# A change to a kernel

A Trainium2 kernel in raw Bass. Each change is traced through the code before it is run; then its result is given, and at the end why.

## The inputs

From the reference program:

~~~python
D_MODEL = 1024
BATCH = 1
SEQ = 1024
DEPTH = 2
DEC_BATCH = 8
DEC_SEQ = 1
PAST_LEN = 2048
PAGE_SIZE = 128
A_HEADS = 4
A_DK = 128
A_DV = 128
HGRN_CHUNK = 64
B_HEADS = 8
B_KV_HEADS = 2
B_GROUP = B_HEADS // B_KV_HEADS
B_HD = 64
L_CMP = 32
D_CMP = 16
CMP_HID = 64
L_SLC = 64
N_SEL = 16
WINDOW = 512
Q_BLOCK = 128
SEL_FORCE = 1e9
CONV_DIM = D_MODEL
CONV_W = 3
D_FF = 2816
EPS = 1e-6
N_A = (DEPTH + 1) // 2
N_C = DEPTH // 2
AB_MIX = A_HEADS * A_DV + B_HEADS * B_HD
KV_W = 2 * B_KV_HEADS * B_HD
AB_SPLIT = (A_HEADS * A_DK, A_HEADS * A_DK, A_HEADS * A_DV, A_HEADS * A_DV,
            B_HEADS * B_HD, KV_W, KV_W, KV_W, 3 * B_HEADS)
AB_IN = sum(AB_SPLIT)
kernel_name = 'hgrn2_nsa_shortconv_convffn_step'
_drawn_inputs = setup_inputs
def setup_inputs(seed: int = 0) -> dict:
    key = jax.random.key(seed)
    ks = iter(jax.random.split(key, 32))
    def nrm(shape, scale):
        return jax.random.normal(next(ks), shape, jnp.float32) * scale
    def gain(shape):
        return 1.0 + nrm(shape, 0.05)
    n_pages = PAST_LEN // PAGE_SIZE
    n_used = DEC_BATCH * n_pages
    n_pool = (5 * n_used + 3) // 4
    wb = min(WINDOW, PAST_LEN)
    page_table = jax.random.permutation(next(ks), n_pool)[:n_used].reshape(DEC_BATCH, n_pages).astype(jnp.int32)
    return {
        'x_prompt': nrm((BATCH, SEQ, D_MODEL), 1.0),
        'x_sample': nrm((DEC_BATCH, DEC_SEQ, D_MODEL), 1.0),
        'cache_cmp_kv': nrm((n_pool, PAGE_SIZE, N_A, 2, B_KV_HEADS, B_HD), 1.0),
        'cache_slc_kv': nrm((n_pool, PAGE_SIZE, N_A, 2, B_KV_HEADS, B_HD), 1.0),
        'state_win_kv': nrm((N_A, DEC_BATCH, wb, 2, B_KV_HEADS, B_HD), 1.0),
        'state_hgrn': nrm((N_A, DEC_BATCH, A_HEADS, A_DK, A_DV), 0.5),
        'state_sconv': nrm((N_C, DEC_BATCH, CONV_W - 1, CONV_DIM), 1.0),
        'state_ffn': nrm((DEPTH, DEC_BATCH, CONV_W - 1, 2 * D_FF), 1.0),
        'page_table': page_table,
        'norm_mix': gain((DEPTH, D_MODEL)),
        'norm_ffn': gain((DEPTH, D_MODEL)),
        'norm_final': gain((D_MODEL,)),
        'ab_w_in': nrm((N_A, D_MODEL, AB_IN), D_MODEL ** -0.5),
        'ab_w_out': nrm((N_A, AB_MIX, D_MODEL), AB_MIX ** -0.5),
        'hgrn_lb_logits': nrm((N_A + 1, A_HEADS * A_DK), 0.5),
        'hgrn_norm': gain((N_A, A_HEADS * A_DV)),
        'cmp_pe': nrm((N_A, 2, L_CMP, B_HD), 0.5),
        'cmp_w1': nrm((N_A, 2, L_CMP * B_HD, CMP_HID), (L_CMP * B_HD) ** -0.5),
        'cmp_w2': nrm((N_A, 2, CMP_HID, B_HD), CMP_HID ** -0.5),
        'c_w_in': nrm((N_C, D_MODEL, 3 * CONV_DIM), D_MODEL ** -0.5),
        'c_conv': nrm((N_C, CONV_W, CONV_DIM), CONV_W ** -0.5),
        'c_w_out': nrm((N_C, CONV_DIM, D_MODEL), CONV_DIM ** -0.5),
        'ffn_up': nrm((DEPTH, D_MODEL, 2 * D_FF), D_MODEL ** -0.5),
        'ffn_conv': nrm((DEPTH, CONV_W, 2 * D_FF), CONV_W ** -0.5),
        'ffn_down': nrm((DEPTH, D_FF, D_MODEL), D_FF ** -0.5),
    }
def setup_inputs(seed=0):
    import zlib
    import numpy as np
    out = dict(_drawn_inputs(seed))
    spreads = {}
    factors = {}
    for name, (base, spread) in spreads.items():
        noise = np.random.default_rng([zlib.crc32(name.encode()), seed]).standard_normal(out[name].shape)
        drawn = base * np.exp(spread * noise) if base else spread * noise
        out[name] = __import__('jax').numpy.asarray(drawn.astype(out[name].dtype))
    for name, factor in factors.items():
        out[name] = (out[name] * factor).astype(out[name].dtype)
    return out
~~~

## The kernel

This version passes the check below. Parts that the changes do not touch are left out, as marked.

~~~python
from contextlib import ExitStack, contextmanager
import numpy as np
import concourse.bass as bass
from concourse import mybir
F32 = mybir.dt.float32
F16 = mybir.dt.float16
I32 = mybir.dt.int32
ALU = mybir.AluOpType
ACT = mybir.ActivationFunctionType
AX_X = mybir.AxisListType.X
ds = bass.ds
P = 128
D = 1024
KD = D // P
T = 1024
NB = 8
TT = T + NB
NC = T // P
# ... lines 19 to 23 left out
HA = 4
LEV = 7
# ... lines 26 to 41 left out
class Chain:
    def __init__(self, engine, sem):
        self.engine, self.sem, self.base, self.k = engine, sem, 0, 0
# ... lines 45 to 49 left out
    def link(self, instruction):
        self.up(instruction)
        self.settle()
    @contextmanager
    def turns(self, count, per):
        start = self.base + self.k
        with self.engine.Fori(0, count) as i:
            self.base, self.k = i * per + start, 0
            yield i
            assert self.k == per, f"the body raises {self.k} times, not {per}"
        self.base, self.k = start + count * per, 0
def at(i, per, first):
    return first if i is None else i * per + first
HEAD_TILES = 5
HEAD_PS = HEAD_TILES + 1 + 1 + NC + 1
PLAN = {}
PLAN_N = {}
def plan():
    u, w = 2, 0
    for name, tiles, chunks in (
        ("norm0", 1, 0), ("heads", HA * HEAD_PS, HA * HEAD_TILES), ("kv", 12, 6), ("gates", 1, 0),
# ... lines 71 to 83 left out
def program(nc, x, wk8, wdn, small, cst, hmask, s_hgrn, wgate, pages, cmp_t, slc_kt, slc_v, win_kt, win_v, state_win,
            w1, w2, pe_t, csn, bias_w, bias_s, tri, table, table_c, s_ff, w_ff, s_sc, w_sc,
            o_y, o_hgrn_p, o_hgrn_s, o_cmp_p, o_slc_p, o_win_p, o_cmp_s, o_slc_s, o_win_s, o_sc, o_ff):
    with ExitStack() as ctx:
        def sb(name, shape, dt=F32):
            return ctx.enter_context(nc.sbuf_tensor(name, shape, dt))
        def sem(name):
            return ctx.enter_context(nc.semaphore(name))
# ... lines 92 to 94 left out
        R = sb("R", [P, 31900])
        sm = sb("sm", [P, NORMS * KD + 12])
        lb = sb("lb", [P, 5, HA])
# ... lines 98 to 100 left out
        PS = ctx.enter_context(nc.psum_tensor("PS", [P, 8, 512], F32))
# ... lines 102 to 118 left out
        QE = reg(o + 8200, T)
        KE = reg(o + 9224, T)
        VH = reg(o + 10248, NC + 2, P)
        AM = reg(o + 11528, 2, (LEV + 1) * P)
        AT = reg(o + 13576, 2, P)
        KN = reg(o + 13832, 2, P)
        OT = reg(o + 14088, TT)
        S = reg(o + 15120, P)
        EE = reg(o + 15248, NC)
        VMs = reg(o + 11528, NB, P)[0:NB]
        WG = sb("WG", [P, KD, 3 * HB])
        HM = sb("HM", [P, LEV + 1, P])
        KVT = reg(8256, 4, TT)
        VSL, VWN = reg(12384, NC, P), reg(13408, NC, P)
        SNT = reg(14432, 6, P)
        GT = reg(15200, NC + 1, 3 * HB)
# ... lines 135 to 161 left out
        HF = HM[:, :, :].rearrange("p a b -> p (a b)")
# ... lines 163 to 166 left out
        TAB, TABC = reg(15416, T + 640), reg(17080, NC, 64)
# ... lines 168 to 171 left out
        U = [reg(WK + n * WKW, WKW) for n in range(2)]
        Y = [reg(WK + (2 + n) * WKW, TT) for n in range(2)]
        o = WK + 4 * WKW
        FS = reg(o, 2 * KF, 2, NB)
        FW = reg(o + 704, 2 * KF, 3)
        FO = reg(o + 836, 2 * KF, 2 * (NB + 1))
        CSS = reg(o + 1628, KD, 2, NB)
        CSW = reg(o + 1756, KD, 3)
        CO = reg(o + 1780, KD, 2 * (NB + 1))
        SQ = [reg(WK + n * WKW + 2, TT) for n in range(2)]
        FWD = reg(31668, 2 * KF)
        def halves(v):
            return v.bitcast(F16)
        H2 = halves(hT[:, :, :].rearrange("p a b -> p (a b)")).rearrange("p (k s n) -> p k s n", s=2, n=TT)
        Z2 = halves(reg(0, KF * TT)).rearrange("p (k s n) -> p k s n", s=2, n=TT)
        W2H = halves(reg(28852, 2 * WCH)).rearrange("p (w s n) -> p w s n", w=2, s=2)
        HN = reg(0, KD, TT)
        ACC, RS = reg(WK + 2 * WKW, TT), reg(WK + 3 * WKW, TT)
        x_in = [sem(f"x_in{k}") for k in range(KD)]
        c_in = sem("c_in")
        w_in = [sem(f"w_in{n}") for n in range(2)]
        ps_full = sem("ps_full")
        ps_free = [sem(f"ps_free{n}") for n in range(2)]
        sq_here = sem("sq_here")
        acc_here = sem("acc_here")
        h_here = sem("h_here")
        lb_exp = sem("lb_exp")
        lb_sum = sem("lb_sum")
        f_here = sem("f_here")
        k_here = sem("k_here")
        la_here = sem("la_here")
        a_here = sem("a_here")
        diff_here = sem("diff_here")
        exp_here = sem("exp_here")
        g_here = sem("g_here")
        sl_in = sem("sl_in")
        vm_here = sem("vm_here")
        sn_here = sem("sn_here")
        so_here = sem("so_here")
# ... lines 211 to 216 stand in the diff
        s_out = sem("s_out")
        half_used = sem("half_used")
        nat_out = sem("nat_out")
        snat_out = sem("snat_out")
        w1_zero = sem("w1_zero")
        w1_in = sem("w1_in")
        xc_in = [sem(f"xc_in{n}") for n in range(2)]
        xc_sw = [sem(f"xc_sw{n}") for n in range(2)]
        vec_in = sem("vec_in")
        win_in = sem("win_in")
        bias_in = sem("bias_in")
        tri_in = sem("tri_in")
        qb_zero = sem("qb_zero")
        qb_here = sem("qb_here")
        sx_max = sem("sx_max")
        sx_exp = sem("sx_exp")
        pc_here = sem("pc_here")
        kb_in = [sem(f"kb_in{n}") for n in range(2)]
        kb_sw = [sem(f"kb_sw{n}") for n in range(2)]
        kb_used = sem("kb_used")
        vb_in = [sem(f"vb_in{n}") for n in range(2)]
        vb_sw = [sem(f"vb_sw{n}") for n in range(2)]
        vb_used = sem("vb_used")
        rank_done = sem("rank_done")
        sp_here = sem("sp_here")
        win_copied = sem("win_copied")
        tab_in = sem("tab_in")
        sc_full = sem("sc_full")
        sc_free = sem("sc_free")
        mx_here = sem("mx_here")
        ex_here = sem("ex_here")
        rg_here = sem("rg_here")
        t_full = sem("t_full")
        t_free = sem("t_free")
        pv_full = sem("pv_full")
        pv_free = sem("pv_free")
        ob_here = sem("ob_here")
        rd_here = sem("rd_here")
        pw_here = sem("pw_here")
# ... lines 256 to 283 left out
        def bank(u):
            return PS[:, 3 * (u % 2):3 * (u % 2) + 3, :]
        def wide(u):
            return bank(u)[:, :, 0:TW]
# ... lines 288 to 291 left out
        def wait_free(e, u, i=None, per=0):
            e.wait_ge(ps_free[u % 2], at(i, per // 2, u // 2))
        def wait_emptied(e, u, i=None, per=0):
            wait_free(e, u + 2, i, per)
# ... lines 296 to 298 left out
        HP2, HT2 = 2 * HEAD_PS, 2 * HEAD_TILES
# ... lines 300 to 306 left out
        groups = [-(-(i + 1 + min(i + 1, 5) + 1) // 4) for i in range(NC)]
        def blocks(i):
            wide_ones = ([("slc", t, (NC - 1 - i + t) * P) for t in range(i + 1)]
                         + [("win", t, T + (4 - i + t) * P) for t in range(max(0, i - 4), i + 1)])
            return wide_ones[:1] + [("cmp", 0, T + 640)] + wide_ones[1:]
        units = [(i, j, half) for i in range(NC) for j in range(HA) for half in range(2)]
# ... lines 313 to 322 left out
        def spans(i):
            return ((1, slice((NC - 1 - i) * P, T)), (2, slice(T + (4 - min(i, 4)) * P, T + 640)),
# ... lines 325 to 345 left out
        def samples(engine, load, part, signals, turns=(0, NB // 2)):
            with engine.Fori(0, turns[1] - turns[0]) as i:
                for b in range(2):
                    load(engine, part, signals, i + turns[0], b)
# ... lines 350 to 354 left out
        def split_high(act, c, i=None, per=0, width=D):
            n = c % 2
            act.wait_ge(w_in[n], at(i, 8 * per, 16 * ((W_M + c) // 2 + 1)))
            act.activation(W2H[:, n, 0, 0:width], W[:, n, 0:width], ACT.Copy, scale=UNIT).then_inc(wh_here, 1)
# ... lines 359 to 364 left out
        def _(sp):
# ... lines 366 to 369 left out
            sp.dma_start(HM[:, :, :], hmask).then_inc(c_in, 16)
# ... lines 371 to 374 left out
            with sp.Fori(0, HA // 2) as i:
                for hh in range(2):
                    for k in range(HEAD_TILES):
                        w = W_H + hh * HEAD_TILES + k
                        wait_full(sp, U_H + hh * HEAD_PS + k, i, HP2)
# ... lines 380 to 386 left out
            sp.wait_ge(s_out, 16 * (HA + 1))
# ... lines 388 to 394 left out
            sp.wait_ge(mix_here, HA)
# ... lines 396 to 468 left out
            sp.wait_ge(s_out, 16 * 5)
        @block.gpsimd
        def _(pool):
            pool.memset(eps[:, 0:1], EPS).then_inc(ps_free[0], 1)
            pool.memset(eps[:, 1:2], 0.0).then_inc(ps_free[1], 1)
            pool.memset(eps[:, 2:3], 0.0).then_inc(acc_here, 2)
            pool.memset(eps[:, 3:4], 0.0).then_inc(sn_out, 16)
            pool.memset(eps[:, 4:5], 0.0).then_inc(s_out, 16)
# ... lines 477 to 481 left out
            with pool.Fori(0, HA // 2) as i:
                for hh in range(2):
# ... lines 484 to 489 left out
                    wait_emptied(pool, u + 1, i, HP2)
# ... lines 491 to 497 left out
                    pool.wait_ge(s_here, at(i, 2 * (NC + 1), hh * (NC + 1) + 1))
                    pool.tensor_tensor(QE, QE, QT[:, 0:T], ALU.mult)
# ... lines 500 to 503 left out
            pool.wait_ge(mix_here, HA)
            pool.wait_ge(s_out, 16 * (HA + 1))
# ... lines 506 to 516 left out
            for k in range(HA):
# ... lines 518 to 560 left out
        @block.scalar
        def _(act):
            act.wait_ge(lb_sum, 1)
            act.activation(lb[:, 1:3, :], lb[:, 1:3, :], ACT.Exp).then_inc(lb_exp, 1)
            for k in range(KD):
                act.wait_ge(x_in[k], 16)
                act.wait_ge(acc_here, k + 1)
                act.activation(SQ[k % 2], xT[:, k, :], ACT.Square).then_inc(sq_here, 1)
            wait_full(act, U_N0)
            act.activation(three(RS), wide(U_N0), ACT.Sqrt, bias=eps[:, 0:1]).then_inc(ps_free[U_N0 % 2], 1)
            with act.Fori(0, HA // 2) as i:
                for hh in range(2):
                    u = U_H + hh * HEAD_PS
                    h = i * 2 + hh
                    wait_full(act, u, i, HP2)
                    act.activation(three(FT), wide(u), ACT.Sigmoid).then_inc(ps_free[u % 2], 1)
                    act.wait_ge(f_here, at(i, 2, hh + 1))
                    act.activation(AL, FT, ACT.Ln).then_inc(la_here, 1)
                    wait_full(act, u + 1, i, HP2)
                    act.activation(three(QT), wide(u + 1), ACT.Copy).then_inc(ps_free[(u + 1) % 2], 1)
                    act.wait_ge(a_here, at(i, 2 * NC, (hh + 1) * NC))
                    act.activation(QE, AL[:, 0:T], ACT.Exp).then_inc(exp_here, 1)
                    for lev in range(LEV):
                        act.wait_ge(diff_here, at(i, 2 * (LEV + 1), hh * (LEV + 1) + lev + 1))
                        act.activation(G[:, lev, :], G[:, lev, :], ACT.Exp).then_inc(exp_here, 1)
                    act.wait_ge(diff_here, at(i, 2 * (LEV + 1), (hh + 1) * (LEV + 1)))
                    act.activation(KE, KE, ACT.Exp).then_inc(exp_here, 1)
                    wait_full(act, u + 2, i, HP2)
                    act.activation(three(VT), wide(u + 2), ACT.Copy).then_inc(ps_free[u % 2], 1)
                    wait_full(act, u + 3, i, HP2)
                    act.activation(three(mix[:, ds(h, 1), :].rearrange("p a n -> p (a n)")), wide(u + 3), ACT.Sigmoid
                                   ).then_inc(ps_free[(u + 1) % 2], 1)
                    wait_full(act, u + 4, i, HP2)
                    act.activation(three(mix[:, ds(h + HA, 1), :].rearrange("p a n -> p (a n)")), wide(u + 4), ACT.Copy,
                                   scale=HD ** -0.5).then_inc(ps_free[u % 2], 1)
                    wait_full(act, u + 5, i, HP2)
                    v = bank(u + 5)
                    for n in range(2):
                        act.activation(VH[:, 4 * n:4 * n + 4, :], v[:, n, :].rearrange("p (a b) -> p a b", b=P), ACT.Copy)
                    act.activation(VH[0:NB, NC:NC + 2, :], v[0:NB, 2, 0:2 * P].rearrange("p (a b) -> p a b", b=P),
# ... lines 601 to 609 stand in the diff
                    act.activation(G[:, 2, :], bank(u + 15)[:, 0:2, :].rearrange("p a b -> p (a b)"), ACT.Sqrt, bias=eps[:, 0:1])
                    act.activation(G[:, 3, 0:NB], bank(u + 15)[:, 2, 0:NB], ACT.Sqrt,
                                   bias=eps[:, 0:1]).then_inc(ps_free[(u + 1) % 2], 1)
            act.wait_ge(sn_out, 16 * (HA + 1))
            kv_out = (o_cmp_p[:, 0], o_cmp_p[:, 1], o_slc_p[:, 0], o_slc_p[:, 1], o_win_p[:, 0], o_win_p[:, 1])
            kv_out_s = (o_cmp_s[:, 0], o_cmp_s[:, 1], o_slc_s[:, 0], o_slc_s[:, 1], o_win_s[:, WIN - 1, 0],
                        o_win_s[:, WIN - 1, 1])
            held = (KVT[:, 0, :], KVT[:, 1, :], KVT[:, 2, :], VX, KVT[:, 3, :], VX)
            turned = (NAT[:, 0], NAT[:, 1], NAT[:, 2], VSL.rearrange("p a b -> p (a b)"), NAT[:, 3],
                      VWN.rearrange("p a b -> p (a b)"))
            def hold(n):
                wait_full(act, kv_tile[n])
                act.activation(three(held[n]), wide(kv_tile[n]), ACT.Copy).then_inc(ps_free[kv_tile[n] % 2], 1)
            def turn(n):
                u = kv_turn[n]
                wait_full(act, u)
                act.activation(turned[n], bank(u)[:, 0:2, :].rearrange("p a b -> p (a b)"), ACT.Copy)
                act.activation(SNT[0:NB, n, :], bank(u)[0:NB, 2, 0:P], ACT.Copy).then_inc(ps_free[u % 2], 1)
                wait_emptied(act, u)
                rows = turned[n].rearrange("p (c d) -> p c d", d=P)
                if n >= 4:
                    rows = rows[:, NC - WIN // P:]
                act.dma_start(kv_out[n].rearrange("(c p) d -> p c d", p=P), rows).then_inc(nat_out, 16)
                act.dma_start(kv_out_s[n], SNT[0:NB, n, :]).then_inc(snat_out, 16)
            hold(0)
            act.wait_ge(mix_here, HA)
            for n in range(1, 6):
                hold(n)
                turn(n - 1)
            turn(5)
            wait_full(act, U_G)
            act.activation(GT[:, 0:NC, :].rearrange("p a b -> p (a b)"), bank(U_G)[:, 0, 0:NC * 24], ACT.Sigmoid)
            act.activation(GT[0:NB, NC, :], bank(U_G)[0:NB, 0, NC * 24:(NC + 1) * 24], ACT.Sigmoid
                           ).then_inc(ps_free[U_G % 2], 1)
            def squeeze(n, u, i, per, cols):
                hid = bank(u)
                wait_full(act, u, i, per)
                if i is None:
                    act.activation(PB, hid[:, 2, 0:2], ACT.Copy).then_inc(pb_here, 1)
                    act.wait_ge(pb_here, 1)
                act.activation(HID[:, 0, 0:cols], hid[:, 0, 0:cols], ACT.Silu, bias=PB[:, 0:1])
                act.activation(HID[:, 1, 0:cols], hid[:, 1, 0:cols], ACT.Silu, bias=PB[:, 1:2]).then_inc(ps_free[u % 2], 1)
                wait_full(act, u + 1, i, per)
                kv = bank(u + 1)
                act.activation(KC[:, ds(n, 1), 0:cols], kv[:, 0:1, 0:cols], ACT.Copy)
                act.activation(VC[0:cols, ds(n, 1), :], kv[0:cols, 1:2, 0:P], ACT.Copy).then_inc(ps_free[(u + 1) % 2], 1)
# ... lines 656 to 687 left out
            def heads_out(pair):
                i, j = pair // HA, pair % HA
                act.wait_ge(pv_full, 2 * pair + 2)
                act.activation(mix[:, HA + j, i * P:(i + 1) * P], PS[:, 6 + pair % 2, 0:P], ACT.Copy).then_inc(pv_free, 1)
            def second(n, i, j, half):
                for g in range(groups[i]):
                    m = len(blocks(i)[4 * g:4 * g + 4])
                    act.wait_ge(t_full, group_at[n] + g + 1)
                    act.activation(PT[:, half, 4 * g * P:(4 * g + m) * P], PS[:, 4 + (group_at[n] + g) % 2, 0:m * P], ACT.Copy
# ... lines 697 to 704 left out
            act.wait_ge(pv_free, HA * NC)
            for k in range(HA, 2 * HA):
                act.activation(H2[:, k, 0, :], mix[:, k, :], ACT.Copy).then_inc(mix_hb, 1)
# ... lines 708 to 710 left out
            def after_norm(norm):
                u = PLAN[f"norm{norm}"][0]
                wait_full(act, u)
                act.activation(three(RS), wide(u), ACT.Sqrt, bias=eps[:, 0:1]).then_inc(ps_free[u % 2], 1)
                if norm < 4:
                    for k in range(KD):
                        act.wait_ge(t_here, KD * (norm - 1) + k + 1)
                        act.activation(H2[:, k, 0, :], HN[:, k, :], ACT.Copy).then_inc(hi_here, 1)
# ... lines 719 to 744 left out
            def ffn_up(name, tiles, pairs):
                u, c = PLAN[name][0], STEP[name]
                def turn(i, widths):
                    for p in range(2):
                        for n in range(2):
# ... lines 750 to 755 left out
                            act.activation(three(U[n][:, 2:2 + TT]), wide(t), ACT.Copy, scale=1 / UNIT).then_inc(u_here, 1)
                            act.activation(three(Y[n]), wide(t), ACT.Copy, scale=FWD[:, ds(i * 4 + k, 1)]
                                           ).then_inc(ps_free[t % 2], 1)
# ... lines 759 to 761 left out
                        act.activation(Z2[:, ds(i * 2 + p, 1), 0, :], Y[0].unsqueeze(1), ACT.Copy).then_inc(zhi_here, 1)
# ... lines 763 to 765 left out
            def last_tap(n, sent):
                act.wait_ge(up_in, 16 * sent)
                act.activation(FWD, FW[:, :, 2], ACT.Copy, scale=1 / UNIT).then_inc(fwd_here, 1)
# ... lines 769 to 772 left out
            down_squares("down0", 2, 2 * KF, 0)
            u, c = PLAN["conv_in"][0], STEP["conv_in"]
            with act.Fori(0, KD // 2) as i:
                for n in range(2):
                    v = u + 3 * n
                    wait_full(act, v, i, 6)
                    split_high(act, c + 3 * n + 2, i, 6)
                    act.wait_ge(u_here, at(i, 2, 2 * KF + n))
                    act.activation(three(Y[0]), wide(v), ACT.Copy, scale=1 / UNIT).then_inc(ps_free[v % 2], 1)
                    wait_full(act, v + 1, i, 6)
                    split_high(act, c + 3 * n + 3, i, 6)
                    wait_full(act, v + 2, i, 6)
                    split_high(act, c + 3 * n + 4, i, 6)
                    wait_emptied(act, v + 2, i, 6)
                    act.activation(Z2[:, ds(i * 2 + n, 1), 0, :], Y[1].unsqueeze(1), ACT.Copy).then_inc(cy_hi, 1)
            stage_squares("conv_out", 3, 2 * KF + KD)
            last_tap(2, 6)
            ffn_up("up1", 2 * KF + KD, KF)
            down_squares("down1", 4, 4 * KF + KD, KD, last=True)
        @block.vector
        def _(dve):
            own = Chain(dve, dve_done)
            dve.memset(ACC, 0.0).then_inc(dve_done, 1)
            own.k += 1
            dve.wait_ge(c_in, 16 * 5)
            lg = sm[:, NORMS * KD:NORMS * KD + 8].rearrange("p (a h) -> p a h", a=2)
            own.link(dve.tensor_tensor(lb[:, 0, :], lg[:, 0, :], lg[:, 1, :], ALU.max))
            dve.tensor_tensor(lb[:, 1, :], lg[:, 0, :], lb[:, 0, :], ALU.subtract)
            dve.tensor_tensor(lb[:, 2, :], lg[:, 1, :], lb[:, 0, :], ALU.subtract).then_inc(lb_sum, 1)
            dve.wait_ge(lb_exp, 1)
            own.link(dve.tensor_tensor(lb[:, 0, :], lb[:, 1, :], lb[:, 2, :], ALU.add))
            own.link(dve.reciprocal(lb[:, 0, :], lb[:, 0, :]))
            own.link(dve.tensor_tensor(lb[:, 3, :], lb[:, 1, :], lb[:, 0, :], ALU.mult))
            own.link(dve.tensor_scalar(lb[:, 4, :], lb[:, 3, :], -1.0, 1.0, ALU.mult, ALU.add))
            for k in range(KD):
                dve.wait_ge(sq_here, k + 1)
                dve.wait_ge(acc_here, k + 2)
                dve.tensor_tensor(ACC, ACC, SQ[k % 2], ALU.add).then_inc(acc_here, 1)
            wait_emptied(dve, U_N0)
            own.link(dve.reciprocal(RS, RS))
# ... lines 813 to 819 stand in the diff
                    wait_emptied(dve, u, i, HP2)
                    dve.tensor_scalar(FT, FT, lb[:, 4, ds(h, 1)], lb[:, 3, ds(h, 1)], ALU.mult, ALU.add
                                      ).then_inc(f_here, 1)
                    dve.wait_ge(la_here, at(i, 2, hh + 1))
                    for c in range(NC):
                        a = AL[:, c * P:(c + 1) * P]
                        dve.tensor_tensor_scan(a, ones, a, 0.0, ALU.mult, ALU.add).then_inc(a_here, 1)
                    dve.wait_ge(a_here, at(i, 2 * NC, (hh + 1) * NC))
                    for lev in range(LEV):
                        m = 1 << lev
                        a = AL[:, 0:T].rearrange("p (n t m) -> p n t m", t=2, m=m)
                        g = G[:, lev, :].rearrange("p (n t m) -> p n t m", t=2, m=m)
                        mid = a[:, :, 0, m - 1:m].to_broadcast([P, T // (2 * m), m])
                        dve.tensor_tensor(g[:, :, 0, :], mid, a[:, :, 0, :], ALU.subtract)
                        dve.tensor_tensor(g[:, :, 1, :], a[:, :, 1, :], mid, ALU.subtract).then_inc(diff_here, 1)
                    a = AL[:, 0:T].rearrange("p (n m) -> p n m", m=P)
                    dve.tensor_tensor(KE.rearrange("p (n m) -> p n m", m=P), a[:, :, P - 1:P].to_broadcast([P, NC, P]),
                                      a, ALU.subtract).then_inc(diff_here, 1)
                    dve.wait_ge(exp_here, at(i, 2 * (LEV + 2), hh * (LEV + 2) + 1))
                    dve.tensor_copy(EE.unsqueeze(2), QE.rearrange("p (n m) -> p n m", m=P)[:, :, P - 1:P]
                                    ).then_inc(s_here, 1)
                    wait_emptied(dve, u + 5, i, HP2)
                    dve.tensor_tensor(VMs, VH[0:NB, NC:NC + 1, :].to_broadcast([NB, NB, P]),
                                      ident[0:NB, 0:NB].unsqueeze(2).to_broadcast([NB, NB, P]), ALU.mult
                                      ).then_inc(vm_here, 1)
                    wait_full(dve, u + 6, i, HP2)
                    dve.wait_ge(sl_in, at(i, 32, 16 * (hh + 1)))
                    dve.wait_ge(sn_out, at(i, 32, 16 * (hh + 1)))
                    ps = bank(u + 6)
                    for b in range(NB):
                        ins = dve.scalar_tensor_tensor(SN[:, b, :], SL[:, b, :], FT[:, T + b:T + b + 1],
                                                       ps[:, b // 4, (b % 4) * P:(b % 4 + 1) * P], ALU.mult, ALU.add)
# ... lines 852 to 875 stand in the diff
                    gain = sm[:, ds(h + (NORMS * KD + 8), 1)]
                    own.up(dve.scalar_tensor_tensor(OT[:, 0:T], OT[:, 0:T], gain, G[:, 2, :], ALU.mult, ALU.mult))
                    own.link(dve.scalar_tensor_tensor(OT[:, T:TT], OT[:, T:TT], gain, G[:, 3, 0:NB], ALU.mult, ALU.mult))
                    m = mix[:, ds(h, 1), :].rearrange("p a n -> p (a n)")
                    dve.tensor_tensor(m, m, OT, ALU.mult).then_inc(mix_here, 1)
            dve.wait_ge(w1_in, 16 * 6)
            for k in range(2):
                own.up(dve.tensor_scalar(PEB[:, k, :], W1[:, k, 0, :], PE_T[:, k, 0:1], None, ALU.mult))
            for r in range(1, CMP):
                own.settle()
                for k in range(2):
                    ins = dve.scalar_tensor_tensor(PEB[:, k, :], W1[:, k, r, :], PE_T[:, k, r:r + 1], PEB[:, k, :],
                                                   ALU.mult, ALU.add)
                    if r < CMP - 1:
                        own.up(ins)
                    else:
                        ins.then_inc(peb_here, 1)
            wait_full(dve, U_S - 1)
            dve.wait_ge(qb_zero, 1)
            qf = QB.rearrange("p b c -> p (b c)")
            for half in range(2):
                rows = slice(64 * half, 64 * half + 64)
                for j in range(HA):
                    ins = dve.tensor_copy(qf[rows, j + 4 * half:j + 4 * half + 72 * (NB - 1) + 1:72],
                                          mix[rows, HA + j, T:TT])
            ins.then_inc(qb_here, 1)
            wait_full(dve, U_S)
            ps = bank(U_S)
            dve.tensor_tensor(G24, ps[0:64, 1, 0:24], H24, ALU.mult)
            dve.tensor_tensor(PC[:, 0:NCS], ps[0:64, 0, 0:NCS], BC, ALU.add).then_inc(ps_free[U_S % 2], 1)
            wait_emptied(dve, U_S)
            own.link(dve.tensor_reduce(GS, G24.rearrange("p (h c) -> p c h", c=3), AX_X, ALU.add))
            dve.tensor_reduce(NM[:, 0:1], PC[:, 0:NCS], AX_X, ALU.max, negate=True).then_inc(sx_max, 1)
            wait_full(dve, U_S + 1)
            ps = bank(U_S + 1)
            dve.wait_ge(vec_in, 32)
            dve.tensor_tensor(SW[:, 0:WIN], ps[0:64, 0, :], BW[:, 0:WIN], ALU.add)
            dve.tensor_tensor(SW[:, WIN:WIN + 1], ps[0:64, 1, 0:1], BW[:, WIN:WIN + 1], ALU.add
                              ).then_inc(ps_free[(U_S + 1) % 2], 1)
            wait_emptied(dve, U_S + 1)
            dve.tensor_reduce(NM[:, 2:3], SW, AX_X, ALU.max, negate=True).then_inc(sx_max, 1)
            dve.wait_ge(sx_exp, 1)
            own.link(dve.reciprocal(RI[:, 0:1], DS[:, 0:1]))
# ... lines 919 to 922 left out
            dve.tensor_copy(IT[0:NCS], bank(U_S + 2)[0:NCS, 0, 0:64]).then_inc(ps_free[U_S % 2], 1)
            dve.wait_ge(sx_exp, 2)
            own.link(dve.reciprocal(RI[:, 2:3], DS[:, 2:3]))
            dve.tensor_scalar(SW, SW, RI[:, 2:3], GS[:, 2:3], ALU.mult, ALU.mult).then_inc(sw_here, 1)
            wait_full(dve, U_S + 3)
            ps = bank(U_S + 3)
            dve.tensor_copy(SCO, ps[0:64, 0, 0:NBLK])
            dve.tensor_copy(PCT[0:NCS], ps[0:NCS, 1, 0:64]).then_inc(ps_free[(U_S + 3) % 2], 1)
            wait_emptied(dve, U_S + 3)
            own.link(dve.memset(SCO[:, 0:1], 1e9))
            own.link(dve.memset(SCO[:, NBLK - 2:NBLK], 1e9))
# ... lines 934 to 937 left out
            own.link(dve.tensor_tensor(TB, other, mine, ALU.is_equal))
            own.link(dve.tensor_tensor(TB, TB, TRI, ALU.mult))
            own.link(dve.tensor_tensor(TA, TA, TB, ALU.add))
            own.link(dve.tensor_reduce(RANK, TA, AX_X, ALU.add))
# ... lines 942 to 945 left out
            own.link(dve.tensor_tensor(sb3, sb3, SELB[:, 0:NBLK - 1].unsqueeze(2).to_broadcast([64, NBLK - 1, 64]), ALU.add))
            wait_full(dve, U_S + 5)
            d, e = bank(U_S + 4), bank(U_S + 5)
            flat = "p a b -> p (a b)"
            dve.tensor_tensor(SX[:, PAST:PAST + 1], d[0:64, 2, 0:1], SB[:, PAST:PAST + 1], ALU.add)
            dve.tensor_tensor(SX[:, 0:1024], d[0:64, 0:2, :].rearrange(flat), SB[:, 0:1024], ALU.add
                              ).then_inc(ps_free[U_S % 2], 1)
            dve.tensor_tensor(SX[:, 1024:PAST], e[0:64, 0:2, :].rearrange(flat), SB[:, 1024:PAST], ALU.add
                              ).then_inc(ps_free[(U_S + 1) % 2], 1)
            wait_emptied(dve, U_S + 4)
            wait_emptied(dve, U_S + 5)
            dve.tensor_reduce(NM[:, 1:2], SX, AX_X, ALU.max, negate=True).then_inc(sx_max, 1)
            dve.wait_ge(sx_exp, 3)
            own.link(dve.reciprocal(RI[:, 1:2], DS[:, 1:2]))
            own.link(dve.tensor_scalar(SX, SX, RI[:, 1:2], GS[:, 1:2], ALU.mult, ALU.mult))
# ... lines 961 to 964 left out
            ps = bank(U_S + 6)
            dve.tensor_copy(PTS.rearrange(flat), ps[:, 0:2, :].rearrange(flat))
            dve.tensor_copy(PTW.rearrange(flat), ps[:, 2, 0:256])
            dve.tensor_copy(PN.rearrange(flat), ps[0:NB, 2, 256:384]).then_inc(ps_free[U_S % 2], 1)
            wait_full(dve, U_S + 7)
            own.link(dve.tensor_reduce(OB, bank(U_S + 7)[:, 0, 0:320].rearrange("p (a c) -> p c a", c=64), AX_X, ALU.add))
            ob = OB.rearrange("p (b h) -> p h b", h=HB)
            dve.tensor_copy(mix[0:64, HA:2 * HA, T:TT], ob[0:64, 0:HA, :])
            dve.tensor_copy(mix[64:128, HA:2 * HA, T:TT], ob[64:128, HA:2 * HA, :]).then_inc(ps_free[(U_S + 7) % 2], 1)
# ... lines 974 to 977 left out
            psf = PS[:, :, :].rearrange(flat)
            dve.wait_ge(tab_in, 32)
            def first(n, i, j, half):
# ... lines 981 to 983 left out
                for c, cols in spans(i):
                    tab = TABC[:, i, 0:NCP] if c == 0 else TAB[:, cols]
                    ins = dve.scalar_tensor_tensor(SS[:, n % 3, cols], tab, NSL[:, j + 4 * half:j + 4 * half + 1],
                                                   psf[:, cols], ALU.mult, ALU.add)
                ins.then_inc(sc_free, 1)
                dve.wait_ge(sc_free, n + 1)
                for c, cols in spans(i):
                    ins = dve.tensor_reduce(NG[:, n % 3, c:c + 1], SS[:, n % 3, cols], AX_X, ALU.max, negate=True)
# ... lines 992 to 1018 left out
            dve.wait_ge(mix_a, HA)
            for k in range(HA, 2 * HA):
                dve.wait_ge(mix_hb, k - HA + 1)
                dve.tensor_tensor(H2[:, k, 1, :], mix[:, k, :], H2[:, k, 0, :], ALU.subtract).then_inc(mix_b, 1)
            def add_tile(u, k, n, norm, i):
                wait_full(dve, u + n, i, 2)
                t = xT[:, ds(k, 1), :].rearrange("p a (n m) -> p (a n) m", n=TN)
                dve.scalar_tensor_tensor(t, wide(u + n), 1 / UNIT, t, ALU.mult, ALU.add).then_inc(ps_free[(u + n) % 2], 1)
                dve.wait_ge(sq_here, at(i, 2, KD * norm + n + 1))
                dve.wait_ge(acc_here, at(i, 2, KD * norm + n + 2))
                dve.tensor_tensor(ACC, ACC, SQ[n], ALU.add).then_inc(acc_here, 1)
            def normed(norm):
                wait_emptied(dve, PLAN[f"norm{norm}"][0])
                own.link(dve.reciprocal(RS, RS))
# ... lines 1033 to 1040 left out
            def residual(name, norm):
                u, c = PLAN[name][0], STEP[name]
                own.link(dve.memset(ACC, 0.0))
# ... lines 1044 to 1048 left out
            def down_residual(name, norm, last=False):
                u, c = PLAN[name][0], STEP[name]
                own.link(dve.memset(ACC, 0.0))
# ... lines 1052 to 1061 left out
            def taps(y, row, old, weight, last=None):
                own.up(dve.scalar_tensor_tensor(y[:, 0:T], row[:, 1:1 + T], weight(1), y[:, 0:T], ALU.mult, ALU.add))
                own.link(dve.scalar_tensor_tensor(y[:, T:TT], old(1), weight(1), y[:, T:TT], ALU.mult, ALU.add))
                own.up(dve.scalar_tensor_tensor(y[:, 0:T], row[:, 0:T], weight(0), y[:, 0:T], ALU.mult, ALU.add))
                ins = dve.scalar_tensor_tensor(y[:, T:TT], old(0), weight(0), y[:, T:TT], ALU.mult, ALU.add)
                if last is None:
                    own.link(ins)
                else:
                    ins.then_inc(last, 1)
            def ffn_up(name, tiles, pairs):
# ... lines 1072 to 1083 left out
                with own.turns(KF // 2 - 1, 14) as i:
# ... lines 1085 to 1091 left out
            with own.turns(KD // 2, 8) as i:
                for n in range(2):
# ... lines 1094 to 1104 left out
                    dve.tensor_scalar(Y[1], U[n][:, 2:2 + TT], CSW[:, ds(t, 1), 2], None, ALU.mult
                                      ).then_inc(ps_free[(v + 1) % 2], 1)
# ... lines 1107 to 1111 left out
                    dve.scalar_tensor_tensor(three(Y[1]), wide(v + 2), 1 / UNIT, three(Y[1]), ALU.mult, ALU.mult
                                             ).then_inc(ps_free[v % 2], 1)
# ... lines 1114 to 1119 left out
        def _(pe):
# ... lines 1121 to 1136 left out
                ins.then_inc(ps_full, 1)
            norm(U_N0, 0)
            pe.wait_ge(h_here, KD)
            with pe.Fori(0, HA // 2) as i:
                for hh in range(2):
                    u = U_H + hh * HEAD_PS
                    for k in range(HEAD_TILES):
                        tile(u + k, W_H + hh * HEAD_TILES + k, hT, i, HP2, HT2)
                    wait_free(pe, u + 5, i, HP2)
                    wait_emptied(pe, u + 2, i, HP2)
                    pe.wait_ge(k_here, at(i, 2, hh + 1))
                    ps = bank(u + 5)
                    for c in range(NC):
                        pe.transpose(ps[:, c // 4, (c % 4) * P:(c % 4 + 1) * P], VT[:, c * P:(c + 1) * P], ident)
                    pe.transpose(ps[0:NB, 2, 0:P], VT[:, T:TT], ident)
                    pe.transpose(ps[0:NB, 2, P:2 * P], KT[:, T:TT], ident).then_inc(ps_full, 1)
                    wait_free(pe, u + 6, i, HP2)
                    pe.wait_ge(vm_here, at(i, 2, hh + 1))
                    pss = bank(u + 6)
                    for n in range(2):
                        ins = pe.matmul(pss[:, n, :], VH[0:NB, NC + 1, :], VMs[:, 4 * n:4 * n + 4, :],
                                        start=True, stop=True)
                    ins.then_inc(ps_full, 1)
                    def att(c):
                        uc = u + 7 + c
                        wait_free(pe, uc, i, HP2)
                        ps = bank(uc)
                        tok = slice(c * P, (c + 1) * P)
                        pe.matmul(ps[:, 0, 0:P], KT[:, tok], QT[:, tok], start=True, stop=True)
                        for lev in range(LEV):
                            n = lev + 1
                            pe.matmul(ps[:, n // 4, (n % 4) * P:(n % 4 + 1) * P], G[:, lev, tok], G[:, lev, tok],
                                      start=True, stop=True)
                        pe.transpose(ps[:, 2, 0:P], KE[:, tok], ident).then_inc(ps_full, 1)
                    pe.wait_ge(g_here, at(i, 2 * (LEV + 1), (hh + 1) * (LEV + 1)))
                    att(0)
                    pe.wait_ge(sn_here, at(i, 2, hh + 1))
                    for b in range(NB):
                        ins = pe.matmul(pss[:, 2, b:b + 1], SN[:, b, :], QT[:, T + b:T + b + 1], start=True, stop=True)
                    ins.then_inc(so_here, 1)
# ... lines 1177 to 1190 stand in the diff
                    ps = bank(u + 15)
                    for n in range(2):
                        pe.matmul(ps[:, n, :], mean_v, G[:, 0, n * 512:(n + 1) * 512], start=True, stop=True)
                    pe.matmul(ps[:, 2, 0:NB], mean_v, G[:, 1, 0:NB], start=True, stop=True).then_inc(ps_full, 1)
            held = (KVT[:, 0, :], KVT[:, 1, :], KVT[:, 2, :], VX, KVT[:, 3, :], VX)
            def turn(n):
                u = kv_turn[n]
                wait_free(pe, u)
                wait_emptied(pe, kv_tile[n])
                ps = bank(u)
                for c in range(NC):
                    pe.transpose(ps[:, c // 4, (c % 4) * P:(c % 4 + 1) * P], held[n][:, c * P:(c + 1) * P], ident)
                pe.transpose(ps[0:NB, 2, 0:P], held[n][:, T:TT], ident).then_inc(ps_full, 1)
            tile(kv_tile[0], W_KV, hT)
            for n in range(1, 6):
                tile(kv_tile[n], W_KV + n, hT)
                turn(n - 1)
            turn(5)
            wait_free(pe, U_G)
            for c in range(NC + 1):
                tok = slice(c * P, min((c + 1) * P, TT))
                for k in range(KD):
                    ins = pe.matmul(bank(U_G)[0:min(P, TT - c * P), 0, c * 24:(c + 1) * 24], hT[:, k, tok], WG[:, k, :],
                                    start=(k == 0), stop=(k == KD - 1))
            ins.then_inc(ps_full, 1)
            def squeeze(u, i, per, cols, source):
                wait_free(pe, u, i, per)
                ps = bank(u)
                for k in range(2):
                    for r in range(CMP):
                        ins = pe.matmul(ps[:, k, 0:cols], W1[:, k, r, :], source(k, r), start=(r == 0), stop=(r == CMP - 1))
                if i is None:
                    pe.wait_ge(peb_here, 2)
                    for k in range(2):
                        ins = pe.matmul(ps[:, 2, k:k + 1], PEB[:, k, :], ones[:, 0:1], start=True, stop=True)
                ins.then_inc(ps_full, 1)
                wait_free(pe, u + 1, i, per)
                wait_emptied(pe, u, i, per)
                kv = bank(u + 1)
# ... lines 1230 to 1243 left out
            ps = bank(U_S)
            pe.matmul(ps[0:64, 1, 0:24], B8T, GT[0:NB, NC, :], start=True, stop=True)
# ... lines 1246 to 1250 left out
            ps = bank(U_S + 1)
# ... lines 1252 to 1259 left out
            pe.matmul(bank(U_S + 2)[0:NCS, 0, 0:64], PC[:, 0:NCS], SAME, start=True, stop=True).then_inc(ps_full, 1)
            wait_free(pe, U_S + 3)
            ps = bank(U_S + 3)
# ... lines 1263 to 1268 left out
            d, e = bank(U_S + 4), bank(U_S + 5)
# ... lines 1270 to 1283 left out
            ps = bank(U_S + 6)
# ... lines 1285 to 1294 left out
            ps = bank(U_S + 7)
# ... lines 1296 to 1311 left out
            def first(n, i, j, half):
                rows = slice(64 * half, 64 * half + 64)
                q = mix[rows, HA + j, i * P:(i + 1) * P]
                psf = PS[:, :, :].rearrange("p a b -> p (a b)")
# ... lines 1316 to 1325 left out
            def second(n, i, j, half):
                bl = blocks(i)
                rows = slice(64 * half, 64 * half + 64)
                def values(g):
# ... lines 1330 to 1332 left out
                    for b, (kind, t, _) in enumerate(bl[4 * g:4 * g + 4]):
# ... lines 1334 to 1338 left out
                        ins = pe.matmul(PS[rows, 6 + n // 2 % 2, 0:P], v, p, start=(g == b == 0),
# ... lines 1340 to 1342 left out
                for g in range(groups[i]):
                    if group_at[n] + g >= 2:
                        pe.wait_ge(t_free, group_at[n] + g - 1)
                    for b, (kind, _, c) in enumerate(bl[4 * g:4 * g + 4]):
                        m = NCP if kind == "cmp" else P
                        ins = pe.transpose(PS[0:m, 4 + (group_at[n] + g) % 2, b * P:(b + 1) * P],
# ... lines 1349 to 1356 left out
            pe.wait_ge(pv_free, HA * NC)
# ... lines 1358 to 1391 left out
            stage("mix_out", H2, lambda f: pe.wait_ge(*((mix_a, f + 1) if f < HA else (mix_b, f - HA + 1))))
# ... lines 1393 to 1402 left out
def kernel(**inputs):
# ... lines 1404 to 1414 left out
    pair = [np.concatenate([j * HD + r(HD), (j + HA) * HD + r(HD)]) for j in range(HA)]
    chunks = []
    for h in range(HA):
        chunks += [columns(ab, off + h * P + r(P)) for off in (512, 0, 1024, 1536)] + [columns(ab, 2048 + pair[h])]
    chunks += [columns(ab, 2560 + n * P + r(P)) for n in range(6)]
    mixed = np.concatenate([r(HA * P)] + [HA * P + p for p in pair])
# ... lines 1421 to 1443 left out
    csn[0:64, 0:64] = row[:, None] // HA == row[None] // HA
# ... lines 1445 to 1461 left out
    dist_c = (r(NC) * P)[None, :, None] + r(P)[:, None, None] - (r(64) * STRIDE + CMP - 1)[None, None]
# ... lines 1463 to 1481 left out
    made = {
        "o_y": (P, KD, TT), "o_hgrn_p": (HA, P, P), "o_hgrn_s": (NB, HA, P, P), "o_cmp_p": (T, 2, P), "o_slc_p": (T, 2, P),
# ... lines 1484 to 1510 left out
~~~

## The check

Each version is built for the chip and then run in the instruction-level simulator with its race detector on. The run must end, and the outputs must be finite and agree with the reference within bounds. A version can fail by a data race, a semaphore race, a deadlock, NaN or inf, wrong values, a read of memory that it has not written, or a refusal by the build. The simulator fills memory that was never written with NaN and refuses most reads of bytes that still belong to an earlier tile.

## Change 1, to the kernel above

~~~diff
--- before.py
+++ after.py
@@ -211,6 +211,7 @@
         at_here = sem("at_here")
         oc_here = sem("oc_here")
         s_here = sem("s_here")
+        ot_here = sem("ot_here")
         ot_sq = sem("ot_sq")
         mix_here = sem("mix_here")
         sn_out = sem("sn_out")
@@ -601,9 +602,13 @@
                                    ACT.Copy).then_inc(ps_free[(u + 1) % 2], 1)
                     act.wait_ge(sn_here, at(i, 2, hh + 1))
                     act.dma_start(o_hgrn_s[:, ds(h, 1)].rearrange("b a k v -> k (b a) v"), SN).then_inc(sn_out, 16)
+                    for c in range(NC):
+                        act.wait_ge(oc_here, at(i, 2 * NC, hh * NC + c + 1))
+                        act.activation(OT[:, c * P:(c + 1) * P], PS[:, 6, 0:P], ACT.Copy).then_inc(ot_here, 1)
                     act.wait_ge(s_here, at(i, 2 * (NC + 1), (hh + 1) * (NC + 1)))
                     act.dma_start(o_hgrn_p[ds(h, 1)].rearrange("a k v -> k a v"), S.unsqueeze(1)).then_inc(s_out, 16)
                     wait_emptied(act, u + 14, i, HP2)
+                    act.wait_ge(ot_here, at(i, 2 * NC, (hh + 1) * NC))
                     act.activation(G[:, 0, 0:T], OT[:, 0:T], ACT.Square)
                     act.activation(G[:, 1, 0:NB], OT[:, T:TT], ACT.Square).then_inc(ot_sq, 1)
                     wait_full(act, u + 15, i, HP2)
@@ -813,7 +818,7 @@
             for k in range(KD):
                 dve.scalar_tensor_tensor(hT[:, k, :], xT[:, k, :], sm[:, k:k + 1], RS, ALU.mult, ALU.mult
                                          ).then_inc(h_here, 1)
-            with own.turns(HA // 2, 2 * 11) as i:
+            with own.turns(HA // 2, 2 * 3) as i:
                 for hh in range(2):
                     u = U_H + hh * HEAD_PS
                     h = i * 2 + hh
@@ -852,24 +857,30 @@
                     ins.then_inc(sn_here, 1)
                     dve.wait_ge(so_here, at(i, 2, hh + 1))
                     dve.tensor_copy(OT[:, T:TT], ps[:, 2, 0:NB]).then_inc(ps_free[u % 2], 1)
+                    def state(c):
+                        new = PS[:, 7, 0:P]
+                        dve.wait_ge(oc_here, at(i, 2 * NC, hh * NC + c + 1))
+                        if c == 0:
+                            dve.wait_ge(s_out, at(i, 32, 16 * (hh + 1)))
+                            dve.tensor_copy(S, new).then_inc(s_here, 1)
+                        else:
+                            dve.wait_ge(s_here, at(i, 2 * (NC + 1), hh * (NC + 1) + c + 1))
+                            dve.scalar_tensor_tensor(S, S, EE[:, c:c + 1], new, ALU.mult, ALU.add).then_inc(s_here, 1)
                     for c in range(NC):
                         uc = u + 7 + c
                         ps = bank(uc)
                         wait_full(dve, uc, i, HP2)
                         am = AM[:, c % 2, :]
-                        own.link(dve.tensor_tensor(am, ps[:, 0:2, :].rearrange("p a b -> p (a b)"),
-                                                   HM[:, :, :].rearrange("p a b -> p (a b)"), ALU.mult))
-                        dve.tensor_reduce(AT[:, c % 2, :], am.rearrange("p (l t) -> p t l", t=P), AX_X, ALU.add)
-                        dve.tensor_copy(KN[:, c % 2, :], ps[:, 2, 0:P]).then_inc(at_here, 1)
-                        dve.wait_ge(oc_here, at(i, 2 * NC, hh * NC + c + 1))
-                        if c == 0:
-                            dve.wait_ge(s_out, at(i, 32, 16 * (hh + 1)))
-                            dve.tensor_copy(S, ps[:, 2, 2 * P:3 * P]).then_inc(s_here, 1)
-                        else:
-                            dve.wait_ge(s_here, at(i, 2 * (NC + 1), hh * (NC + 1) + c + 1))
-                            dve.scalar_tensor_tensor(S, S, EE[:, c:c + 1], ps[:, 2, 2 * P:3 * P], ALU.mult, ALU.add
-                                                     ).then_inc(s_here, 1)
-                        dve.tensor_copy(OT[:, c * P:(c + 1) * P], ps[:, 2, P:2 * P]).then_inc(ps_free[uc % 2], 1)
+                        dve.tensor_copy(KN[:, c % 2, :], ps[:, 2, 0:P])
+                        dve.tensor_tensor(am, ps[:, 0:2, :].rearrange("p a b -> p (a b)"),
+                                          HM[:, :, :].rearrange("p a b -> p (a b)"), ALU.mult
+                                          ).then_inc(ps_free[uc % 2], 1)
+                        wait_emptied(dve, uc, i, HP2)
+                        dve.tensor_reduce(AT[:, c % 2, :], am.rearrange("p (l t) -> p t l", t=P), AX_X, ALU.add
+                                          ).then_inc(at_here, 1)
+                        if c:
+                            state(c - 1)
+                    state(NC - 1)
                     wait_emptied(dve, u + 15, i, HP2)
                     dve.reciprocal(G[:, 2, :], G[:, 2, :])
                     own.link(dve.reciprocal(G[:, 3, 0:NB], G[:, 3, 0:NB]))
@@ -1177,14 +1188,16 @@
                     for c in range(NC):
                         if c + 1 < NC:
                             att(c + 1)
-                        ps = bank(u + 7 + c)
+                        out = PS[:, 6, 0:P]
                         tok = slice(c * P, (c + 1) * P)
                         pe.wait_ge(at_here, at(i, 2 * NC, hh * NC + c + 1))
-                        pe.matmul(ps[:, 2, P:2 * P], VH[:, c, :], AT[:, c % 2, :], start=True, stop=(c == 0))
+                        if c:
+                            pe.wait_ge(ot_here, at(i, 2 * NC, hh * NC + c))
+                        pe.matmul(out, VH[:, c, :], AT[:, c % 2, :], start=True, stop=(c == 0))
                         if c:
                             pe.wait_ge(s_here, at(i, 2 * (NC + 1), hh * (NC + 1) + c + 1))
-                            pe.matmul(ps[:, 2, P:2 * P], S, QE[:, tok], start=False, stop=True)
-                        pe.matmul(ps[:, 2, 2 * P:3 * P], KN[:, c % 2, :], VH[:, c, :], start=True, stop=True
+                            pe.matmul(out, S, QE[:, tok], start=False, stop=True)
+                        pe.matmul(PS[:, 7, 0:P], KN[:, c % 2, :], VH[:, c, :], start=True, stop=True
                                   ).then_inc(oc_here, 1)
                     wait_free(pe, u + 15, i, HP2)
                     pe.wait_ge(ot_sq, at(i, 2, hh + 1))
~~~

### Trace

1. The diff, in order.
 - It adds semaphore `ot_here`.
 - ACT, per head: eight waits on `oc_here`, each followed by a copy of `PS[:, 6, 0:P]` into `OT` that raises `ot_here`. A wait on all eight precedes the squares.
 - DVE turn constant: `2 * 11` becomes `2 * 3`.
 - DVE chunk loop: order becomes KN copy, mask multiply (raises `ps_free[uc % 2]`), `wait_emptied`, reduce (raises `at_here`), then `state(c - 1)`. `state(NC - 1)` follows the loop. State now reads `PS[:, 7, 0:P]`, and the DVE copy into `OT` is gone.
 - PE chunk loop: output goes to bank 6 and the state product to bank 7, with an `ot_here` wait for c > 0.

2. Turn constant. `turns` asserts `self.k == per`. The old body had 8 links in the chunk loop plus `G[:, 3]` reciprocal, one `up` and one `link`, so 11 per head. Now 3 per head remain, 6 per trip, which equals `2 * 3`. The assertion holds.

3. Banks. `bank(u)` covers banks 0-2 or 3-5, so 6 and 7 are outside it. `PS` is [P, 8, 512], so each index is legal. The printed other users of 6 and 7 are attention's, `PS[:, 6 + pair % 2, 0:P]` and `PS[rows, 6 + n // 2 % 2, 0:P]`, after the heads. Does attention's first write follow the last head's readers? PE passes `ot_sq` of the last head, which ACT raises after all copies and after `s_here` 9 per head. Both readers are finished by then.

4. Bank 6, within a head. PE at c waits `ot_here >= hh*8 + c`. For c=1 that is 1, the copy of chunk 0; for c=4, copies 0-3; for c=7, copies 0-6. ACT's copy c waits `oc_here >= hh*8 + c + 1`, raised by the last matmul of chunk c. Matmuls complete in program order, as the Trainium skill's TensorE page states, so both output matmuls have landed. PE's next bank 6 write waits for that copy, so no bank conflict exists there.

5. Bank 6 at c=0 has no `ot_here` wait. Can head 1 overwrite head 0's chunk 7 before ACT reads it? PE passed `ot_sq >= 1` in head 0, and ACT raises it after `ot_here >= 8`. Across a loop trip, i=1 hh=0, the previous wait was `ot_sq >= 2`, behind `ot_here >= 16`. The order holds.

6. Bank 7. Chunk c's KN matmul overwrites what `state(c - 1)` reads. PE waits `s_here >= hh*9 + c + 1`. The EE copy gives 1, state(0) gives 2, state(c-1) gives c+1. At c=1 the wait is 2; at c=7 it is 8. At c=0 of the next head, ACT's wait for 9 per head precedes `ot_sq`, so state(7) has ended. DVE reads bank 7 while PE may write bank 6 for chunk c's first product: distinct banks, and ACT on bank 6 is likewise distinct.

7. Accumulation. The output group is `start=True` then `start=False` in bank 6, with nothing else started in that bank between. The KN matmul's start clears only bank 7, per the Trainium skill's PSUM page. For c=0, one matmul suffices.

8. S. `state(c)` writes S after `oc_here >= hh*8 + c + 1`, so after chunk c's read of S. Chunk c+1 reads S after `s_here` c+2. `state(0)` keeps the `s_out` wait for the outgoing DMA. The multiply by `EE[:, c:c+1]` waits for the prior state, whose count also covers the EE copy. Each head's state goes out after `s_here` reaches 9 per head. All ordered.

9. Early release of `uc`. The multiply raises `ps_free`, following the KN copy on DVE; DVE's queue is strict FIFO, and the mark sits on the later instruction of the two. Both reads of the three banks are then over. Nothing else of `uc` is read later, since outputs moved to 6 and 7. There is still one increment per uc, so counts remain.

10. The removed link guarded multiply against reduce. Its replacement is `wait_emptied(dve, uc, ...)`. Could another engine's increment meet it? Take uc = u+7 with u odd: the even semaphore must hold (u+9)//2. PE wrote u+7 only after `wait_free` saw (u+7)//2, including ACT's release of u+5. The missing increment is DVE's own, and u+9's cannot come before it. Reduce therefore reads a finished `am`.

11. Slot reuse of AM, AT and KN, by parity. Before iteration c writes slot c % 2, iteration c-1 ran `state(c - 2)`, which waits `oc_here` c-1 in the head. That implies PE has used AT and KN of chunk c-2, and by `at_here` that the reduce of c-2 is over. For c=1, c-1=0 runs no state; slot 1 was last used in the previous head's chunk 7, which `state(7)` covered. At c=0, VMs overlays slot 0; PE finished reading it before `wait_full(dve, u + 6)` passed. KN at `at_here`: its copy precedes the reduce on DVE.

12. Deadlock question. DVE at c waits for att(c), then for chunk c-1's `oc_here`. PE issues att(c) before chunk c-1's products, and att(c) needs only the release of uc-2, made at iteration c-2. Chunk c-1 needs reduce c-1, state(c-2) and ACT copy c-2, all earlier. At the tail, state(7) needs chunk 7, which needs reduce 7, state(6) and copy 6. ACT's loop needs only `oc_here`, after `sn_here`, which PE and DVE reach independently; att(0..7) needs no ACT release past u+5. No cycle.

13. OT. ACT writes columns 0 to 1023; DVE still writes T to TT before its release of u+6, which `wait_emptied(act, u + 14)` covers. ACT's squares wait `ot_here` 8 per head. DVE's gain pass waits for u+15's release, later than those. Next head's ACT copy follows the new `at_here`, issued on DVE after the old read of OT in `m * OT`. No overlap stays unordered.

14. G, QE, QT, VH reuse. ACT's squares overwrite G levels 0 and 1 after u+14 is full, hence after att(7). In the next head, ACT's writes of QT, QE and VH follow its own wait for chunk 7's `oc_here`. Pool's K and some of SP's load waits are in left-out lines; the printed order keeps PE's last reads ahead of `f_here` of the next head.

15. Legality. ACT and DVE may read fp32 PSUM; DVE's state step has one PSUM tensor input, and the multiply one. Copy adds no table function outside the sets. One semaphore is added; the total cannot be formed from the printed lines.

16. Weighing. The riskiest accesses are the first products of a new head in banks 6 and 7, with no direct wait. They are closed by PE's `ot_sq` wait, behind ACT's `ot_here` and `s_here` waits. A left-out dependence on the old release point is the remaining risk; the forecast is a pass.

Verdict before the run: it passes the check (chance of passing: 88 in 100).

### Result

The version passed the check.

## Why change 1 passed

A near version failed with a data race:

~~~text
PsumBankConflict: PSUM bank conflict (core 0): DVE READ(PS) and the earlier Activation READ(PS) both use PSUM bank 6, partitions 0-31, and nothing orders them: the earlier instruction is Activation instruction #30 and engine DVE is only synchronized with Activation instructions through #28.
Prior Instruction I-2686 : ACT Activation wait:S[oc_here]>=R[Activation_tmp_2617] out=[dt.float32@R_set+29504:[[31900, 128], [1, 128]]] in=[dt.float32@PS_set+3072:[[4096, 128], [1, 128]], 0, 1, 0] func=ActivationFunctionType.Copy  update:S[ot_here]++1
[cut]
~~~

From that version to this one:

~~~diff
--- before.py
+++ after.py
@@ -605,5 +605,5 @@
                     for c in range(NC):
                         act.wait_ge(oc_here, at(i, 2 * NC, hh * NC + c + 1))
-                        act.activation(OT[:, c * P:(c + 1) * P], PS[:, 6 + c % 2, 0:P], ACT.Copy).then_inc(ot_here, 1)
+                        act.activation(OT[:, c * P:(c + 1) * P], PS[:, 6, 0:P], ACT.Copy).then_inc(ot_here, 1)
                     act.wait_ge(s_here, at(i, 2 * (NC + 1), (hh + 1) * (NC + 1)))
                     act.dma_start(o_hgrn_p[ds(h, 1)].rearrange("a k v -> k a v"), S.unsqueeze(1)).then_inc(s_out, 16)
@@ -859,5 +859,5 @@
                     dve.tensor_copy(OT[:, T:TT], ps[:, 2, 0:NB]).then_inc(ps_free[u % 2], 1)
                     def state(c):
-                        new = PS[:, 6 + c % 2, P:2 * P]
+                        new = PS[:, 7, 0:P]
                         dve.wait_ge(oc_here, at(i, 2 * NC, hh * NC + c + 1))
                         if c == 0:
@@ -1189,14 +1189,14 @@
                         if c + 1 < NC:
                             att(c + 1)
-                        ps = PS[:, 6 + c % 2, :]
+                        out = PS[:, 6, 0:P]
                         tok = slice(c * P, (c + 1) * P)
                         pe.wait_ge(at_here, at(i, 2 * NC, hh * NC + c + 1))
-                        if c >= 2:
-                            pe.wait_ge(ot_here, at(i, 2 * NC, hh * NC + c - 1))
-                        pe.matmul(ps[:, 0:P], VH[:, c, :], AT[:, c % 2, :], start=True, stop=(c == 0))
+                        if c:
+                            pe.wait_ge(ot_here, at(i, 2 * NC, hh * NC + c))
+                        pe.matmul(out, VH[:, c, :], AT[:, c % 2, :], start=True, stop=(c == 0))
                         if c:
                             pe.wait_ge(s_here, at(i, 2 * (NC + 1), hh * (NC + 1) + c + 1))
-                            pe.matmul(ps[:, 0:P], S, QE[:, tok], start=False, stop=True)
-                        pe.matmul(ps[:, P:2 * P], KN[:, c % 2, :], VH[:, c, :], start=True, stop=True
+                            pe.matmul(out, S, QE[:, tok], start=False, stop=True)
+                        pe.matmul(PS[:, 7, 0:P], KN[:, c % 2, :], VH[:, c, :], start=True, stop=True
                                   ).then_inc(oc_here, 1)
                     wait_free(pe, u + 15, i, HP2)
~~~

The change moves two PSUM readers apart from their chunk bank: ACT now copies the output of each chunk while DVE reads the state product. Both start from the same `oc_here` increment, so nothing orders the two reads of one chunk against each other. What keeps this right is the bank choice: ACT reads `PS[:, 6, 0:P]` and DVE reads `new = PS[:, 7, 0:P]`.

The near version put both results of a chunk in `PS[:, 6 + c % 2, :]`, the output at columns `0:P` and the state product at `P:2 * P`. Its message names a DVE read and an Activation read of bank 6, the latter the copy that raises `ot_here`. The columns are disjoint and both are reads, yet the Trainium skill's PSUM page says that two engines on one bank and quadrant collide, reads against reads included. That rule, which the message enforces, decides the case.

One fixed bank per reader leaves a single output buffer, so PE now waits `ot_here` at `hh * NC + c` before each output with c > 0. Bank 7 is rewritten only after `s_here` reaches `hh * (NC + 1) + c + 1`, which is `state(c - 1)`. At c = 0 of a later head, `ot_sq` stands behind ACT's waits on `ot_here` and `s_here`.

On a chip. No chip run of this version is shown, and a pass in the simulator leaves that open.

The trace in hindsight. The forecast was right. Step 6 decided it: "DVE reads bank 7 while PE may write bank 6", with ACT and DVE "likewise distinct". Steps 4 to 6 close the reuse of both banks.

Step 12 is false in "att(c) needs only the release of uc-2": `wait_free(pe, uc, ...)` needs that, but `att(0)` also follows `g_here`, and its uc-2 is u+5, released by ACT, not at an iteration of the DVE loop. No cycle follows. Step 11 holds: `state(c - 2)` waits for `oc_here` at `hh * NC + c - 1`, which covers chunk c-2, and the step treats c = 1, where iteration 0 runs no state, on its own.

Step 14 rested partly on left-out Pool and SP lines; the pass settles that doubt in the simulator.

To carry over. When a change lets two engines read PSUM results released by the same semaphore increment and nothing else orders the two reads, check that the results lie in different banks (or quadrants); disjoint columns and read-only access do not suffice.
